# A change to a kernel

A Trainium2 kernel in raw Bass. Each change is traced through the code before it is run; then its result is given, and at the end why.

## The inputs

From the reference program:

~~~python
D_MODEL = 1024
BATCH = 1
SEQ = 512
DEPTH = 2
GRID_W = 64
CTX_LEN = 256
D_FF = 4 * D_MODEL
N_MOD = 6
MLA_HEADS = 8
QK_NOPE = 64
QK_ROPE = 32
QK_DIM = QK_NOPE + QK_ROPE
V_DIM = 64
MLA_WIDTH = MLA_HEADS * V_DIM
Q_LORA = 256
KV_LORA = 128
AXIS_DIM = QK_ROPE // 2
ROPE_THETA = 10000.0
Q_BLOCK = 128
SM_SCALE = 1.0 / math.sqrt(QK_DIM)
CONF_WIDTH = 256
CONF_K = 31
SC_WIDTH = 256
SC_K = 3
MIX_WIDTH = MLA_WIDTH + CONF_WIDTH + SC_WIDTH
Q_END = Q_LORA
KV_START = Q_END
KV_END = KV_START + KV_LORA
ROPE_END = KV_END + QK_ROPE
CONF_END = ROPE_END + 2 * CONF_WIDTH
IN_WIDTH = CONF_END + 3 * SC_WIDTH
EPS = 1e-6
DEPTH_2 = 1
HEAD_DIM = 64
ROPE_DIMS = HEAD_DIM // 4
ROPE_THETA_2 = 500000.0
NORM_EPS = 1e-6
NEG_INF = -1e30
NSA_HEADS = 8
NSA_KV_GROUPS = 2
NSA_Q_PER_KV = NSA_HEADS // NSA_KV_GROUPS
CMP_BLOCK = 32
CMP_STRIDE = 16
CMP_HIDDEN = 256
SLC_BLOCK = 64
SLC_TOPN = 16
FORCE_SCORE = 1e3
WIN = 512
NSA_QBLOCK = 64
DIL_PATTERNS = ((128, 1), (512, 4), (2048, 16))
def setup_inputs(seed=0):
    out = dict(first_inputs(seed))
    for name, value in second_inputs(seed + 1).items():
        if name != "x":
            out[name + "_2"] = value
    return out
def setup_inputs(seed=0):
    import zlib
    import numpy as np
    out = dict(_drawn_inputs(seed))
    spreads = {}
    factors = {'g_q': 4.124,
     'conf_dw_b': 3.534,
     'conf_ln_b': 4.733,
     'norm1_g_2': 4.546,
     'nsa_q_norm_2': 8.0,
     'nsa_k_norm_2': 8.0,
     'cmp_pe_k_2': 6.522,
     'dil_q_norm_2': 8.0,
     'dil_k_norm_2': 8.0,
     'cmp_pe_v_2': 6.922,
     'norm2_g_2': 8.0}
    for name, (base, spread) in spreads.items():
        noise = np.random.default_rng([zlib.crc32(name.encode()), seed]).standard_normal(out[name].shape)
        drawn = base * np.exp(spread * noise) if base else spread * noise
        out[name] = __import__('jax').numpy.asarray(drawn.astype(out[name].dtype))
    for name, factor in factors.items():
        out[name] = (out[name] * factor).astype(out[name].dtype)
    return out
~~~

## The kernel

This version passes the check below. Parts that the changes do not touch are left out, as marked.

~~~python
from contextlib import ExitStack
import numpy as np
import concourse.bass as bass
from concourse import mybir
ALU = mybir.AluOpType
ACT = mybir.ActivationFunctionType
AX = mybir.AxisListType
F32 = mybir.dt.float32
FR = mybir.dt.float32r
U32 = mybir.dt.uint32
EPS = 1e-6
NEG = -1e30
# ... lines 13 to 17 left out
G_PRE, G_POST, G_PRE2, G_POST2, G_Q, G_KV, DW_B, LN_G, LN_B, G_BR, CW, SW, B_MOD = (
    0, 8, 16, 24, 32, 34, 35, 37, 39, 41, 49, 111, 117)
C_N1, C_N2, C_QN, C_KN, C_DQ, C_DK = 0, 8, 16, 17, 20, 23
UW = 16 + 512 + 16 + 256 + 16
Z_KINDS = ["kv", "kr", "q0", "q1", "g0", "a0", "g1", "a1", "h0", "c0", "h1", "c1", "b0", "b1"]
Z2_KINDS = ["kvc0", "kvc1", "q0", "q1", "q2", "q3", "ks", "kw"]
# ... lines 24 to 36 stand in the diff
    "route_evicted": ("qp", "keys", "g_exp", "chosen", "g"),
# ... lines 38 to 44 stand in the diff
    "att_rows": ("row_max", "recip", "o_scaled", "rope_s", "rope_c", "roped", "kr_copy"),
    "mix_rows": ("z_dve", "m_lo", "relu_sq", "act_lo", "down"),
    "head_rows": ("rope_scaled", "rope_sin", "rope_cos", "rope_add", "blocks"),
    "sparse_rows": ("bs_masked", "bs_max", "bs_less", "bs_sum", "bs_recip", "bs_gate", "bs_gated", "bs_ready",
# ... lines 49 to 51 left out
    "choice": ("first8", "rest", "next8", "top", "sums", "less", "halves", "floats", "g_sum", "g_recip", "g_soft",
# ... lines 53 to 64 left out
    def wait_ge(self, name, key):
        if self.k.counting:
            return
        part = PART_OF.get(name, name)
        s = self.k.signals[part]
        value = s.at[name, key]
        if self.seen.get(part, 0) < value:
            self.seen[part] = value
            self.e.wait_ge(s.sem, value)
    def done(self, name, key, step=1):
        part = PART_OF.get(name, name)
        s = self.k.signals.get(part)
        if s is None:
            s = self.k.signals[part] = Signal(self.k.nc.alloc_semaphore(f"s_{part}"), step)
        s.value += step
        assert self.k.counting or s.at[name, key] == s.value, (name, key)
        s.at[name, key] = s.value
        if step == 1:
            self.recent = (name, key)
        return s.sem, step
# ... lines 85 to 92 left out
class Ring:
# ... lines 94 to 98 left out
    def take(self, eng, key, *ends):
        i, before = self.free.pop(0)
        for end in before:
            eng.wait_ge(*end)
        self.at[key] = self.bufs[i]
        if ends:
            self.free.append((i, ends))
        else:
            self.held[key] = i
        return self.bufs[i]
    def give(self, key, *ends):
        self.free.append((self.held.pop(key), ends))
    def of(self, key):
        return self.at.get(key, self.bufs[0])
class Linear:
    def __init__(self, name, nslab, K, ncol, segs, hh, hl, ready, ends, pair=False, order=None):
        self.name, self.nslab, self.K, self.ncol, self.hh, self.hl = name, nslab, K, ncol, hh, hl
        self.segs = segs if callable(segs) else lambda c: segs
        self.ready, self.ends, self.pair, self.order = ready, ends, pair, order or list(range(K))
# ... lines 118 to 140 left out
def memory(k, nc, io):
    base = Room(nc, (nc.sbuf_base + 63) // 64 * 64)
    new = base.tensor
    k.X = new("X", [128, 8, 768])
    k.Y = new("Y", [128, 8, 768])
    k.stage = [new(f"stage{i}", [128, SLAB]) for i in range(2)]
# ... lines 147 to 152 left out
    k.ident = new("ident", [128, 128])
# ... lines 154 to 157 left out
    new = r.tensor
    k.cols = [new(f"cols{i}", [128, 165]) for i in range(2)]
    k.MODs = [new(f"MODs{i}", [128, 48, 2]) for i in range(2)]
    k.mrow = [new(f"mrow{i}", [128, 256]) for i in range(2)]
    k.csil = new("csil", [128, 48])
# ... lines 163 to 168 left out
    new = z.tensor
# ... lines 170 to 173 left out
    k.CH = new("CH", [128, 2, UW])
# ... lines 175 to 180 left out
    new = Room(nc, z.at).tensor
    k.WQ = new("WQ", [128, 2, 768])
    k.WKV = new("WKV", [128, 1024])
    k.V = new("V", [128, 6, 512])
    k.qr = [new(f"QR{i}", [96, 768]) for i in range(2)]
# ... lines 186 to 194 stand in the diff
    k.HL2 = new("HL2", [128, 8, 512], FR)
    after_h2 = s.at
    k.cosN = new("cosN", [128, 512])
    k.sinN = new("sinN", [128, 512])
# ... lines 199 to 201 left out
    new = Room(nc, s.at).tensor
# ... lines 203 to 231 left out
    new = Room(nc, s.at).tensor
# ... lines 233 to 238 left out
    new = Room(nc, s.at).tensor
# ... lines 240 to 245 left out
    new = Room(nc, g.at).tensor
# ... lines 247 to 262 left out
    k.SX = k.X[:, :, 512:768].rearrange("p c (j n) -> p c j n", j=2)
# ... lines 264 to 266 left out
    new = Room(nc, g.at).tensor
    k.AHp = [new(f"AHp{i}", [128, 4, 512], FR) for i in range(2)]
    k.ALp = [new(f"ALp{i}", [128, 4, 512], FR) for i in range(2)]
    k.GR = [new("GR0", [128, 16, 4, 32]), k.GR1]
    k.AR = [new(f"AR{i}", [128, 512]) for i in range(3)]
def plan_slabs(k, io):
    plan = []
    mods = [[("mod", l, s) for s in range(24)] for l in range(2)]
    k.mods = {}
    def put(name, i, src):
        plan.append((name, i, True, src))
    def mod(m):
        plan.append((m[0:2], m[2], False, io["w_mod"][m[1], m[2]]))
    def woven(name, n, src, rest, each):
        for i in range(n):
            put(name, i, src(i))
            now = [rest.pop(0) for _ in range(min(each(i), len(rest)))]
            k.mods[name, i] = now
            for m in now:
                mod(m)
    for m in mods[0][0:8]:
        mod(m)
    for l in range(2):
        rest = mods[0][8:] if l == 0 else []
        woven(("w_in", l), 7, lambda s: io["w_in"][l, s], rest, lambda s: 2)
        woven(("w_o", l), 4, lambda s: io["w_o"][l, s], rest, lambda s: 1)
        rest = mods[1] if l == 0 else []
# ... lines 294 to 320 left out
    k.plan = plan
    k.slab_of = {(name, i): n for n, (name, i, _, _) in enumerate(plan)}
# ... lines 323 to 329 left out
def landed_slab(n):
    return f"slab{n % 2}", n
def sync_send(k, sp, n):
# ... lines 333 to 335 left out
    if n >= 2:
        if k.plan[n - 2][2]:
            sp.wait_ge("slab_lo", n - 2)
        else:
            sp.wait_ge("mod_mm", k.plan[n - 2][0][1:] + (k.plan[n - 2][1],))
    sp.e.dma_start(k.stage[n % 2][:, 0:src.shape[-1]], src).then_inc(*sp.landed(f"slab{n % 2}", n))
def scalar_split(k, act, n):
# ... lines 343 to 346 left out
    act.wait_ge(*landed_slab(n))
    if o >= 2:
        act.wait_ge("chunk", k.slab_end[k.split_at[o - 2]])
    act.e.activation(k.WH[o % 2][:, 0:w], k.stage[n % 2][:, 0:w], ACT.Copy).then_inc(*act.done("slab_hi", n))
def vector_split(k, dve, n):
    if n >= len(k.plan) or not k.plan[n][2] or n <= dve.split_to:
        return
    dve.split_to = n
    w, o = k.plan[n][3].shape[-1], k.ordinal[n]
    dve.wait_ge("slab_hi", n)
    if o >= 2:
        dve.wait_ge("chunk", k.slab_end[k.split_at[o - 2]])
    dve.e.tensor_tensor(k.WL[o % 2][:, 0:w], k.stage[n % 2][:, 0:w], k.WH[o % 2][:, 0:w].bitcast(F32),
                        ALU.subtract).then_inc(*dve.done("slab_lo", n))
def split_views(k, n, K):
    i, w = k.ordinal[n] % 2, k.plan[n][3].shape[-1]
    return (k.WH[i][:, 0:w].rearrange("p (k n) -> p k n", k=K), k.WL[i][:, 0:w].rearrange("p (k n) -> p k n", k=K))
def mod_closes(l, s):
    return [x for x in ([] if s in (0, 8) else [s - 1]) + ([s] if s in (7, 23) else [])]
def tensor_mod(k, pe, l, s):
    n = k.slab_of[("mod", l), s]
    p = k.psum.take(pe, ("mod", l, s))
    w = k.stage[n % 2][:, :].rearrange("p (k n) -> p k n", k=8)
    pe.wait_ge("csil", 0)
    pe.wait_ge(*landed_slab(n))
    for kk in range(8):
        q = 32 * (kk % 4)
        mm = pe.e.matmul(p[q:q + 32, 0:256], k.csil[:, 2 * kk:2 * kk + 32], w[:, kk, :], start=(kk < 4), stop=(kk >= 4),
                         tile_position=(0, q))
    mm.then_inc(*pe.done("mod_mm", (l, s)))
    for q in mod_closes(l, s):
        p = k.psum.of(("mod", l, q))
        pe.wait_ge("mod_row", (l, q))
        for j in range(2):
            mm = pe.e.transpose(p[:, 512 + 128 * j:640 + 128 * j], k.mrow[q % 2][:, 128 * j:128 * j + 128], k.ident[:, :])
        mm.then_inc(*pe.done("mod_col", (l, q)))
        k.psum.give(("mod", l, q), ("mod_set", (l, q)))
def scalar_mod(k, act, l, s):
    scalar_split(k, act, k.slab_of[("mod", l), s] + 1)
    p = k.psum.of(("mod", l, s))
    act.wait_ge("mod_mm", (l, s))
    if (l, s) >= (0, 2):
        act.wait_ge("mod_col", (l, s - 2) if s >= 2 else (l - 1, s + 22))
    act.e.activation(k.mrow[s % 2][:, :], p[:, 0:256], ACT.Copy).then_inc(*act.done("mod_row", (l, s)))
def vector_mod(k, dve, l, s):
    vector_split(k, dve, k.slab_of[("mod", l), s] + 1)
    for q in mod_closes(l, s):
        p, o = k.psum.of(("mod", l, q)), B_MOD + 2 * q
        dve.wait_ge("mod_col", (l, q))
        m = k.MODs[l][:, 2 * q:2 * q + 2, :]
        dve.e.tensor_reduce(m, p[:, 512:768].rearrange("p (c g r) -> p c r g", c=2, g=4)[:, :, 0:2, :], AX.X,
                            ALU.add).then_inc(*dve.done("mod_sum", (l, q)))
        dve.wait_ge("mod_sum", (l, q))
        dve.e.tensor_tensor(
            m, m, k.cols[l][:, o:o + 2].rearrange("p (c v) -> p c v", v=1).broadcast_to([128, 2, 2]),
            ALU.add).then_inc(*dve.done("mod_set", (l, q)))
def vector_scales(k, dve, l, dst, m, g, plus):
    dve.wait_ge("mod_set", (l, 4 * m + 3))
    for v in range(2):
        dve.e.scalar_tensor_tensor(k.AB[:, dst, :, v], k.MODs[l][:, 8 * m:8 * m + 8, v], plus, k.cols[l][:, g:g + 8],
                                   ALU.add, ALU.mult).then_inc(*dve.done("scale", (l, dst, v)))
def tensor_linear(k, pe, L, ring=None):
    ring = ring or k.psum
    for s, g in L.groups():
        if s is not None:
            n = k.slab_of[L.name, s]
            wh, wl = split_views(k, n, L.K)
            mods = list(k.mods[L.name, s])
            pe.wait_ge("slab_lo", n)
        out = {c: ring.take(pe, (L.name, c), *L.ends(c)) for c in g}
        parts = [L.order] if len(g) == 1 else [[kk] for kk in L.order] if L.K == 8 else [L.order[:-1], L.order[-1:]]
        for part in parts:
# ... lines 419 to 421 left out
            for c in g:
                cs = slice(128 * (c % L.per), 128 * (c % L.per) + 128)
                for kk in part:
                    first, last = kk == L.order[0], kk == L.order[-1]
                    pe.wait_ge(*L.ready(kk))
# ... lines 427 to 438 left out
def scalar_linear(k, act, L):
    for s, g in L.groups():
        if s is not None:
            n = k.slab_of[L.name, s]
            mods = list(k.mods[L.name, s])
# ... lines 444 to 451 left out
def vector_linear(k, dve, L):
    for s, g in L.groups():
        if s is not None:
            n = k.slab_of[L.name, s]
            mods = list(k.mods[L.name, s])
# ... lines 457 to 470 left out
def vector_square_sum(k, dve, name, c, a, b):
    t, before = k.TA.of((name, c)), k.TA.of((name, c - 1))
# ... lines 473 to 475 left out
    dve.e.tensor_tensor(t[:, a:b], t[:, a:b], before[:, a:b], ALU.add).then_inc(*dve.done("sq_sum", (name, c)))
def tensor_stat_sum(k, pe, name, segs, ring=None):
# ... lines 478 to 480 left out
    for (s0, sn) in segs:
        mm = pe.e.matmul(p[:, s0:s0 + sn], k.ones[:, :], t[:, s0:s0 + sn], start=True, stop=True)
    mm.then_inc(*pe.done("stat", (name, 7)))
def tensor_stat(k, pe, name, c, n, segs, ring=None):
# ... lines 485 to 489 left out
    for (s0, sn) in segs:
        mm = pe.e.matmul(p[:, s0:s0 + sn], k.ones[:, :], t[:, s0:s0 + sn], start=(c == 0), stop=(c == n - 1))
# ... lines 492 to 502 left out
def scalar_norm_split(k, act, name, n, segs, shift, hh, *free):
    for c in range(n):
        for (s0, sn) in segs:
# ... lines 506 to 513 left out
            else:
                act.e.activation(hh[:, c, z], t[:, z], ACT.Copy).then_inc(*act.done("norm_hi", (name, c, s0)))
def vector_norm_split(k, dve, name, src, segs, scale, shift, hh, hl, *free):
    def low(c):
        t = k.TD.of((name, c))
        for (s0, sn) in segs:
# ... lines 520 to 527 left out
    for c, s in enumerate(src):
        t = k.TD.take(dve, (name, c), ("norm_lo", (name, c)))
        dve.wait_ge("rstd", name)
        for (s0, sn) in segs:
            z = slice(s0, s0 + sn)
            dve.e.scalar_tensor_tensor(t[:, z], s[:, z], scale(c, s0), r[:, z], ALU.mult, ALU.mult).then_inc(
# ... lines 534 to 539 left out
def vector_add_normed(k, dve, name, segs, scale):
    a, b = span(segs)
    r = k.RS.of(name)
    def add(c):
        dve.wait_ge("norm_t", (name, c, segs[-1][0]))
        t = k.TD.of((name, c))
        dve.e.tensor_tensor(k.X[:, c, a:b], k.X[:, c, a:b], t[:, a:b], ALU.add).then_inc(*dve.done("x_new", (name, c)))
    for c in range(8):
        t = k.TD.take(dve, (name, c), ("x_new", (name, c)))
        dve.wait_ge("rstd", name)
        for (s0, sn) in segs:
            z = slice(s0, s0 + sn)
            dve.e.scalar_tensor_tensor(t[:, z], k.Y[:, c, z], scale(c, s0), r[:, z], ALU.mult, ALU.mult).then_inc(
# ... lines 553 to 563 left out
def sync_start(k, sp, io):
    sp.e.dma_start(k.X[:, :, 0:512], io["xT"]).then_inc(*sp.landed("x_lat"))
    sp.e.dma_start(k.X[:, :, 512:768], io["ctxT"]).then_inc(*sp.landed("x_ctx"))
def pool_start(k, pool, io):
    pool.e.dma_start(k.ident[:, :], io["ident"]).then_inc(*pool.landed("ident"))
    pool.e.dma_start(k.ones[:, :], io["ones"]).then_inc(*pool.landed("ones"))
    for i in range(2):
        pool.e.dma_start(k.cols[i][:, :], io["cols"][i]).then_inc(*pool.landed(f"cols{i}"))
# ... lines 572 to 575 left out
    pool.e.dma_start(k.sinM[:, :], io["sinM"]).then_inc(*pool.landed("sinM"))
def vector_start(k, dve):
    dve.e.memset(k.epsc[:, :], EPS).then_inc(*dve.done("eps", 0))
    dve.e.memset(k.csil[:, :], 0.0).then_inc(*dve.done("csil_zeroed", 0))
# ... lines 580 to 585 stand in the diff
    act.wait_ge("eps", 0)
    act.wait_ge("cols0", 0)
    act.wait_ge("cols1", 0)
    act.wait_ge("cT", 0)
    act.wait_ge("csil_zeroed", 0)
    act.e.activation(k.csil[:, 0:16], k.cT[:, :, :].rearrange("p k v -> p (k v)"), ACT.Silu).then_inc(*act.done("csil", 0))
# ... lines 592 to 595 left out
    for c in range(8):
        scalar_square(k, act, ("x", 0), c, k.X[:, c, :], 0, 768)
def tensor_start(k, pe):
    pe.wait_ge("ident", 0)
# ... lines 600 to 619 left out
def scalar_z(k, act, l):
# ... lines 621 to 623 left out
    act.wait_ge("mod_set", (l, 7))
# ... lines 625 to 628 left out
        kind, p = Z_KINDS[c], k.psum.of((L.name, c))
        if kind[0] in "ac":
            continue
        if kind[0] in "gh":
# ... lines 633 to 647 left out
def vector_z(k, dve, l):
# ... lines 649 to 651 left out
    dve.e.memset(k.U[:, :, :], 0.0).then_inc(*dve.done("zeroed", (l, 0)))
    dve.e.memset(k.CH[:, :, :], 0.0).then_inc(*dve.done("zeroed", (l, 1)))
    dve.wait_ge("scale", (l, 0, 1))
    dve.wait_ge("mod_set", (l, 7))
# ... lines 656 to 658 left out
    for c in vector_linear(k, dve, L):
        kind, p = Z_KINDS[c], k.psum.of((L.name, c))
        if kind[0] not in "ac":
# ... lines 662 to 665 left out
        dve.wait_ge("zeroed", (l, 1))
        for (s0, sn) in L.segs(c):
            i = dve.e.tensor_tensor(padded(dst, j, s0, sn), p[:, s0:s0 + sn], g[:, s0:s0 + sn], ALU.mult)
        i.then_inc(*dve.done("z_dve", (l, kind)))
def att_units(l):
    units = []
    for h in range(8):
        units += [(h, 128 * qt, 0, 768) for qt in range(4)]
        if l == 0:
            units += [(h, 512 + 128 * qt, 512, 256) for qt in range(2)]
    return units
def att_behind(l):
# ... lines 678 to 681 left out
        out += [("tap", 1, j, t) for t in range(3)] + [("conv", 6 + j)]
    out += [("center",), ("sq", "conf", 0), ("sq", "conf", 1), ("silu",)]
    out += [("sq", "br4", 0), ("sq", "br4", 1), ("branch", 4)]
    return out + [("sq", "br6", 0), ("sq", "br6", 1), ("branch", 6)]
# ... lines 686 to 692 stand in the diff
        if u is not None:
            yield "scores", u
            scored.append(u)
            if n % per == per - 4 and u[0] + 1 < 8:
                head = [(u[0] + 1, part) for part in range(3)]
        if head:
# ... lines 699 to 717 stand in the diff
    while behind:
        yield "behind", behind.pop(0)
# ... lines 720 to 726 stand in the diff
def att_count(l):
    return 6 if l == 0 else 4
def tensor_att(k, pe, l):
    segs = both(l)
    tensor_stat(k, pe, ("kvn", l), 0, 1, [LAT, CTX])
    for j in range(2):
        tensor_stat(k, pe, ("qn", l), j, 2, segs)
    p = k.psum.take(pe, ("krot", l), ("rope_s", (l, "k")))
    pe.wait_ge("z_act", (l, "kr"))
    pe.wait_ge("rotM", 0)
    pe.e.matmul(p[0:96, 0:512], k.rotM[:, :], k.KR[:, 0:512], start=True, stop=True).then_inc(*pe.done("rot", (l, "k")))
    for tt in range(6):
# ... lines 739 to 741 left out
        pe.e.matmul(p[:, 0:512], k.ZKV[:, 128 * tt:128 * tt + 128],
                    k.WKV[:, :].rearrange("p (h a d) -> p h a d", h=8, a=2)[:, :, 1, :],
                    start=True, stop=True).then_inc(*pe.done("v_mm", (l, tt)))
    for kind, u in att_order(l):
        if kind == "head":
            tensor_head(k, pe, l, *u)
        elif kind == "scores":
            h, q0, k0, kn = u
            p = k.psum.take(pe, ("s", l, u), ("p_exp", (l, u)))
            qb, kb = k.QR.of((l, h)), k.KRr.of((l, h))
            pe.wait_ge("k_head", (l, h))
            pe.wait_ge("kr_copy", l)
            pe.wait_ge("roped", (l, h))
            for (s0, sn) in ([LAT, CTX] if kn == 768 else [(0, 256)]):
                mm = pe.e.matmul(p[:, s0:s0 + sn], qb[:, q0:q0 + 128], kb[:, k0 + s0:k0 + s0 + sn], start=True, stop=True)
            mm.then_inc(*pe.done("scores", (l, u)))
        elif kind == "turn":
            p, pb = k.psum.take(pe, ("t", l, u), ("p_turned", (l, u))), k.Pb.of((l, u))
            pe.wait_ge("p_exp", (l, u))
            for b in range(u[3] // 128):
                mm = pe.e.transpose(p[:, 128 * b:128 * b + 128], pb[:, 128 * b:128 * b + 128], k.ident[:, :])
# ... lines 763 to 789 stand in the diff
            for (s0, sn) in segs:
                for j in range(2):
                    mm = pe.e.matmul(p[:, s0:s0 + sn], k.ones[:, :], k.Y[:, 4 + j, s0:s0 + sn], start=(j == 0), stop=(j == 1))
            mm.then_inc(*pe.done("center", l))
        elif u[0] == "sq" and u[2] == 1:
            tensor_stat(k, pe, (u[1], l), 0, 2, segs)
        elif u[0] == "silu":
# ... lines 797 to 799 left out
    pe.mark(f"att{l}")
    tensor_stat(k, pe, ("att", l), 3, 4, segs)
def tensor_head(k, pe, l, h, part):
    segs = both(l)
    if part == 0:
# ... lines 805 to 807 left out
        for (s0, sn) in (LAT, CTX):
            mm = pe.e.matmul(p[:, s0:s0 + sn], k.WKV[:, 128 * h:128 * h + 128], k.ZKV[:, s0:s0 + sn], start=True, stop=True)
        mm.then_inc(*pe.done("k_mm", (l, h)))
    elif part == 1:
# ... lines 812 to 814 left out
        for (s0, sn) in segs:
# ... lines 816 to 818 left out
        mm.then_inc(*pe.done("q_mm", (l, h)))
    else:
        p = k.psum.take(pe, ("rot", l, h), ("rope_s", (l, h)))
        pe.wait_ge("q_head", (l, h))
        pe.e.matmul(p[0:96, 0:512], k.rotM[:, :], k.QR.of((l, h))[:, 0:512], start=True,
                    stop=True).then_inc(*pe.done("rot", (l, h)))
def scalar_att(k, act, l):
    segs = both(l)
# ... lines 827 to 835 left out
    for tt in range(6):
        act.wait_ge("v_mm", (l, tt))
        act.e.activation(k.V[:, tt, :], k.psum.of(("v", l, tt))[:, 0:512], ACT.Copy).then_inc(*act.done("v", (l, tt)))
    for kind, u in att_order(l):
        if kind == "head":
            h, part = u
            end = ("scores", (l, (h, att_last(l)) + ((512, 256) if l == 0 else (0, 768))))
            if part == 0:
                kb = k.KRr.take(act, (l, h), end)
                act.wait_ge("kr_copy", l)
                act.wait_ge("k_mm", (l, h))
                act.e.activation(kb[0:64, :], k.psum.of(("kh", l, h))[0:64, 0:768],
                                 ACT.Copy).then_inc(*act.done("k_head", (l, h)))
            elif part == 1:
                qb = k.QR.take(act, (l, h), end)
                act.wait_ge("q_mm", (l, h))
                act.e.activation(qb[:, a:b], k.psum.of(("qh", l, h))[0:96, a:b], ACT.Copy,
                                 scale=SM).then_inc(*act.done("q_head", (l, h)))
        elif kind == "scores":
            n = att_count(l) * u[0] + u[1] // 128
            pb = k.Pb.take(act, (l, u), ("turned", (l, u)))
            act.wait_ge("row_max", (l, u))
            act.e.activation(pb[:, 0:u[3]], k.psum.of(("s", l, u))[:, 0:u[3]], ACT.Exp, bias=k.MX[:, 0, n:n + 1],
                             accum_out=k.MX[:, 1, n:n + 1]).then_inc(*act.done("p_exp", (l, u)))
        elif kind == "turn":
            ptb = k.PTb.take(act, (l, u), ("values", (l, u)))
# ... lines 862 to 873 stand in the diff
                act.wait_ge("centered", (l, 1))
            elif u[1] == "br4":
                act.wait_ge("silu", (l, 1))
            else:
                act.wait_ge("conv", (l, 7))
            scalar_square(k, act, (u[1], l), u[2], k.Y[:, c0 + u[2], :], a, b)
        elif u[0] == "silu":
            scalar_rstd(k, act, ("conf", l), 2, 256, segs, k.psum, ("conf_normed", (l, 1)))
            for j in range(2):
                act.wait_ge("conf_normed", (l, j))
                act.e.activation(k.Y[:, 4 + j, a:b], k.Y[:, 4 + j, a:b], ACT.Silu,
                                 bias=k.cols[l][:, LN_B + j:LN_B + j + 1]).then_inc(*act.done("silu", (l, j)))
        elif u[0] == "branch":
            scalar_rstd(k, act, (f"br{u[1]}", l), 2, 256, segs, k.psum, ("branch", (l, u[1])))
    act.mark(f"att{l}")
def vector_att(k, dve, l):
    segs = both(l)
    a, b = span(segs)
    col = k.cols[l]
    n = UW - 32 if l == 0 else 512
    gain = lambda g: (lambda c: col[:, g + c:g + c + 1])
    dve.wait_ge(*z_linear(k, l).end)
    dve.wait_ge("z_act", (l, "b1"))
    vector_norm_in_place(k, dve, ("kvn", l), [k.ZKV[:, :]], [LAT, CTX], gain(G_KV), ("kv_normed", l))
    vector_norm_in_place(k, dve, ("qn", l), [k.ZQ[:, j, :] for j in range(2)], segs, gain(G_Q), ("q_normed", l))
    vector_rope(k, dve, k.KR, ("krot", l), (l, "k"))
    dve.wait_ge("roped", (l, "k"))
    for buf in k.kr:
        i = dve.e.tensor_copy(buf[64:96, :], k.KR[64:96, :])
    i.then_inc(*dve.done("kr_copy", l))
    for kind, u in att_order(l):
        if kind == "head" and u[1] == 2:
            vector_rope(k, dve, k.QR.of((l, u[0])), ("rot", l, u[0]), (l, u[0]))
        elif kind == "scores":
            m = att_count(l) * u[0] + u[1] // 128
# ... lines 909 to 928 stand in the diff
            _, i, j, t = u
            buf, taps, w0 = ((k.U, 31, CW), (k.CH, 3, SW))[i]
            src = buf[:, j, 16 + t - taps // 2:16 + t - taps // 2 + n]
            w = col[:, w0 + taps * j + t:w0 + taps * j + t + 1]
            if t == 0:
                if (i, j) != (0, 0):
                    dve.wait_ge("conv", (l, 3 + 2 * i + j))
                if i == 0:
                    op = dve.e.tensor_scalar(k.ACC[:, 0:n], src, w, col[:, DW_B + j:DW_B + j + 1], ALU.mult, ALU.add)
                else:
                    op = dve.e.tensor_scalar(k.ACC[:, 0:n], src, w, None, ALU.mult)
# ... lines 940 to 953 left out
        elif u[0] == "center":
            dve.wait_ge("center", l)
            for j in range(2):
                dve.e.scalar_tensor_tensor(k.Y[:, 4 + j, a:b], k.psum.of(("center", l))[:, a:b], -1.0 / 256,
                                           k.Y[:, 4 + j, a:b], ALU.mult, ALU.add).then_inc(*dve.done("centered", (l, j)))
        elif u[0] == "silu":
            r = k.RS.of(("conf", l))
            dve.wait_ge("rstd", ("conf", l))
            for j in range(2):
                dve.e.scalar_tensor_tensor(k.Y[:, 4 + j, a:b], k.Y[:, 4 + j, a:b], col[:, LN_G + j:LN_G + j + 1], r[:, a:b],
                                           ALU.mult, ALU.mult).then_inc(*dve.done("conf_normed", (l, j)))
# ... lines 965 to 969 left out
def vector_rope(k, dve, buf, place, key):
    t = k.TD.take(dve, ("rope", key), ("roped", key))
    dve.wait_ge("rot", key)
    dve.e.tensor_tensor(t[0:96, 0:512], k.psum.of(place)[0:96, 0:512], k.sinM[:, :], ALU.mult).then_inc(
        *dve.done("rope_s", key))
    dve.e.tensor_tensor(buf[:, 0:512], buf[:, 0:512], k.cosM[:, :], ALU.mult).then_inc(*dve.done("rope_c", key))
    dve.wait_ge("rope_s", key)
    dve.wait_ge("rope_c", key)
    dve.e.tensor_tensor(buf[:, 0:512], buf[:, 0:512], t[0:96, 0:512], ALU.add).then_inc(*dve.done("roped", key))
# ... lines 979 to 994 left out
    segs = both(l)
# ... lines 996 to 1010 left out
def scalar_mix(k, act, l):
    segs = both(l)
    a, b = span(segs)
    act.wait_end(f"att{l}", "pe", "dve", "act")
    for c in range(4, 8):
        for (s0, sn) in segs:
            z = slice(s0, s0 + sn)
            act.wait_ge("branch", (l, 6))
            act.e.activation(k.HH[:, c, z], k.Y[:, c, z], ACT.Copy).then_inc(*act.done("m_hi", (l, c, s0)))
# ... lines 1020 to 1022 left out
    for c in scalar_linear(k, act, L):
        act.wait_ge("chunk", (L.name, c))
        act.wait_ge("norm_lo", (("att", l), 3))
        act.e.activation(k.Y[:, c, a:b], k.psum.of((L.name, c))[:, a:b], ACT.Copy).then_inc(*act.done("y", (l, c)))
# ... lines 1027 to 1033 left out
    act.wait_ge("mod_set", (l, 23))
    scalar_norm_split(k, act, ("mlp", l), 8, segs, shift_of(k, l, 3), k.HH, L.end)
    for g in range(8):
        U = up_linear(k, l, g)
        for c in scalar_linear(k, act, U):
# ... lines 1039 to 1044 left out
            act.e.activation(k.AHm[:, c, a:b], t[:, a:b], ACT.Copy).then_inc(*act.done("act_hi", (l, g, c)))
        D = down_linear(k, l, g)
        for c in scalar_linear(k, act, D):
            if g == 0:
                act.wait_ge("chunk", (D.name, c))
                act.wait_ge("x_new", (("y", l), 7))
                act.e.activation(k.Y[:, c, a:b], k.psum.of((D.name, c))[:, a:b], ACT.Copy).then_inc(
# ... lines 1052 to 1060 left out
def vector_mix(k, dve, l):
    segs = both(l)
    a, b = span(segs)
    dve.wait_end(f"att{l}", "pe", "act")
    for c in range(4, 8):
        for (s0, sn) in segs:
# ... lines 1067 to 1085 left out
    for g in range(8):
        U = up_linear(k, l, g)
        for c in vector_linear(k, dve, U):
            t = k.TA.of((U.name, c))
            dve.wait_ge("relu", (l, g, c))
            dve.e.tensor_tensor(t[:, a:b], t[:, a:b], t[:, a:b], ALU.mult).then_inc(*dve.done("relu_sq", (l, g, c)))
# ... lines 1092 to 1097 left out
        for c in vector_linear(k, dve, D):
            if g > 0:
                dve.wait_ge("chunk", (D.name, c))
                dve.wait_ge("down0" if g == 1 else "down", (l, g - 1, c))
                dve.e.tensor_tensor(k.Y[:, c, a:b], k.Y[:, c, a:b], k.psum.of((D.name, c))[:, a:b], ALU.add).then_inc(
# ... lines 1103 to 1150 left out
def scalar_rope(k, act, key, step, src):
    n = 31 if key[0] == "kc" else 512
    if step == 1:
# ... lines 1154 to 1156 left out
        act.e.activation(head_rows(k, key), src, ACT.Copy).then_inc(*act.done("rope_raw", key))
# ... lines 1158 to 1164 left out
def vector_rope2(k, dve, key, step):
# ... lines 1166 to 1168 left out
    if step == 2:
# ... lines 1170 to 1172 left out
        dve.e.scalar_tensor_tensor(raw, raw, head_gain(k, key), r[:, 0:n], ALU.mult, ALU.mult).then_inc(
            *dve.done("rope_scaled", key))
    elif step == 3:
# ... lines 1176 to 1178 left out
        dve.e.tensor_tensor(r[:, 0:n], k.psn.of(("rot", key))[:, 0:n], sin, ALU.mult).then_inc(*dve.done("rope_sin", key))
        dve.e.tensor_tensor(raw, raw, cos, ALU.mult).then_inc(*dve.done("rope_cos", key))
        dve.wait_ge("rope_sin", key)
        dve.wait_ge("rope_cos", key)
        dve.wait_ge("kv_zeroed", 3)
# ... lines 1184 to 1193 left out
        for kk in range(8):
# ... lines 1195 to 1240 left out
def scalar_heads(k, act):
# ... lines 1242 to 1245 left out
    for c in scalar_linear(k, act, L):
        p = k.psn.of((L.name, c))
        if c < 2:
            act.wait_ge("chunk", (L.name, c))
            act.e.activation(k.KVC[:, c, :], p[:, 0:512], ACT.Copy).then_inc(*act.done("kvc", c))
# ... lines 1251 to 1258 left out
    for tt in range(4):
# ... lines 1260 to 1262 left out
        act.e.activation(k.VSW[tt], k.psn.of(("v2a", 0, tt))[:, 0:256], ACT.Copy).then_inc(*act.done("vsw", tt))
        scalar_compress(k, act, 3 + tt)
    act.mark("compress")
    for c in scalar_linear(k, act, gate_linear(k)):
# ... lines 1267 to 1269 left out
        act.e.activation(k.GT[:, :, :], k.psn.of("gates")[:, 0:96].rearrange("p (t x) -> p t x", t=4),
                         ACT.Copy).then_inc(*act.done("gate", 0))
def vector_heads(k, dve):
# ... lines 1273 to 1275 left out
    dve.e.tensor_scalar(k.cols2[:, C_QN:C_QN + 1], k.cols2[:, C_QN:C_QN + 1], 0.125, None,
                        ALU.mult).then_inc(*dve.done("cols_scaled", 0))
    dve.e.tensor_scalar(k.cols2[:, C_DQ:C_DQ + 3], k.cols2[:, C_DQ:C_DQ + 3], 0.125, None,
                        ALU.mult).then_inc(*dve.done("cols_scaled", 1))
    dve.e.memset(k.KS[:, :, :], 0.0).then_inc(*dve.done("kv_zeroed", 0))
    dve.e.memset(k.KW[:, :, :], 0.0).then_inc(*dve.done("kv_zeroed", 1))
    dve.e.memset(k.KCM[:, :, :], 0.0).then_inc(*dve.done("kv_zeroed", 2))
    dve.e.memset(k.VCM[:, :], 0.0).then_inc(*dve.done("kv_zeroed", 3))
# ... lines 1284 to 1297 left out
    dve.e.memset(k.pc[0], 0.0).then_inc(*dve.done("pc_zeroed", 0))
# ... lines 1299 to 1330 left out
    elif i in (5, 6):
        tensor_rope(k, pe, ("kc",), i - 3)
def scalar_compress(k, act, i):
# ... lines 1334 to 1339 left out
    elif i == 2:
        for kv in range(2):
            act.wait_ge("hidt_mm", kv)
            act.e.activation(k.HID[:, kv, :, 0:62],
                             k.psn.of(("hidt", kv))[:, 0:128].rearrange("p (a b) -> p a b", a=2)[:, :, 0:62],
                             ACT.Copy).then_inc(*act.done("hid", kv))
    elif i == 3:
# ... lines 1347 to 1349 left out
        act.e.activation(k.kz[64:128, 0:31], p[64:128, 31:62], ACT.Copy).then_inc(*act.done("kz", 0))
# ... lines 1351 to 1353 left out
    elif i in (4, 5, 6):
# ... lines 1355 to 1367 left out
    elif i in (5, 6):
        vector_rope2(k, dve, ("kc",), i - 3)
def nsa_order():
    yield [("block_scores", 0)]
    units = [(qt, h) for qt in range(4) for h in range(8)]
    scored, turned = [], []
# ... lines 1374 to 1479 left out
def tensor_nsa(k, pe, piece):
    for kind, u in piece:
# ... lines 1482 to 1502 left out
        elif kind == "turn":
            nb, p, pb = u[0] + 1, k.psw.take(pe, ("nt", u), ("ns_turned", u)), k.NPb.of(u)
# ... lines 1505 to 1508 left out
        else:
            qt, h = u
            nb, ptc, ptb = qt + 1, k.PTC.of(qt), k.NPTb.of(u)
# ... lines 1512 to 1523 left out
def scalar_nsa(k, act, piece):
    for kind, u in piece:
# ... lines 1526 to 1542 left out
        elif kind == "turn":
            n = 256 * (u[0] + 1)
            ptb = k.NPTb.take(act, u, ("no_mm", u))
# ... lines 1546 to 1555 left out
    for kind, u in piece:
# ... lines 1557 to 1608 left out
def dil_order():
    scored, turned = [], []
# ... lines 1611 to 1691 left out
def tensor_dil(k, pe, piece):
    for kind, u in piece:
        hp, a, j = u
        if kind == "scores":
# ... lines 1696 to 1698 left out
            for g in range(3):
                o = p[:, 0:512] if g == 0 else p[:, 384 + 128 * g:512 + 128 * g]
                kk = k.KD[hp][:, g, j, :] if g == 0 else k.KD[hp][:, g, j, STRIDED[a]]
# ... lines 1702 to 1709 left out
        else:
            o, ptb = k.psn.take(pe, ("do", u), ("yd", u)), k.DPTb.of(u)
# ... lines 1712 to 1718 left out
def scalar_dil(k, act, piece):
    for kind, u in piece:
# ... lines 1721 to 1726 left out
        elif kind == "turn":
            ptb = k.DPTb.take(act, u, ("do_mm", u))
# ... lines 1729 to 1735 left out
    for kind, u in piece:
# ... lines 1737 to 1862 left out
    for kind, tt, i in pieces:
# ... lines 1864 to 1887 left out
    for kind, tt, i in pieces:
# ... lines 1889 to 1925 left out
    for kind, tt, i in pieces:
# ... lines 1927 to 1947 left out
            dve.e.tensor_tensor(k.CAND[:, h, :, :], sa, sb, ALU.add).then_inc(*dve.done("sums", (tt, h)))
# ... lines 1949 to 1995 left out
    for kind, tt, i in pieces:
# ... lines 1997 to 2015 left out
    for kind, tt, i in pieces:
# ... lines 2017 to 2274 left out
    k.psum = ring(k.ps)
    k.psw, k.psn = ring(k.ps[0:2]), ring([p[:, z:z + 512] for p in k.ps[2:4] for z in (0, 512)])
    k.TA, k.TD, k.RS = ring(k.ta), ring(k.td), ring(k.rs)
    k.G2, k.KRr, k.QR = ring(k.g2), ring(k.kr), ring(k.qr)
    k.Pb, k.PTb, k.OT = ring(k.pb), ring(k.ptb), ring(k.ot)
# ... lines 2280 to 2359 left out
def lay_out(a):
# ... lines 2361 to 2367 left out
    cols = []
# ... lines 2369 to 2371 left out
        cols.append(np.concatenate([columns(a[n][l]) for n in ("g_pre_mix", "g_post_mix", "g_pre_mlp", "g_post_mlp", "g_q", "g_kv",
                                                              "conf_dw_b", "conf_ln_g", "conf_ln_b", "g_branch")]
                                   + [cw, sw, columns(a["b_mod"][l])], 1))
# ... lines 2375 to 2394 left out
    half = lambda s: list(range(s, s + 64))
# ... lines 2396 to 2435 left out
    io = {n: nc.dram_tensor(f"in_{n}", v.shape, F32, kind="ExternalInput").ap() for n, v in arrays.items()}
# ... lines 2437 to 2452 left out
~~~

## The check

Each version is built for the chip and then run in the instruction-level simulator with its race detector on. The run must end, and the outputs must be finite and agree with the reference within bounds. A version can fail by a data race, a semaphore race, a deadlock, NaN or inf, wrong values, a read of memory that it has not written, or a refusal by the build. The simulator fills memory that was never written with NaN and refuses most reads of bytes that still belong to an earlier tile.

## Change 1, to the kernel above

~~~diff
--- before.py
+++ after.py
@@ -24,13 +24,13 @@
 NAT = [slice(128 * i, 128 * i + 128) for i in range(4)]
 STRIDED = [slice(a, 512, 4) for a in range(4)]
 PART_OF = {event: part for part, events in {
-    "att_products": ("k_mm", "q_mm", "v_mm", "rot", "scores", "turned", "values", "pair", "center"),
+    "att_products": ("k_mm", "q_mm", "v_mm", "rot", "scores", "turned", "values", "pair", "turned_sums", "center"),
     "sparse_products": ("hid_mm", "hidt_mm", "kz_mm", "vcm_mm", "gate_mm", "bones", "rot2", "bs_mm", "bt_mm", "ns_mm", "nt_mm", "no_mm"),
     "dilated_products": ("ds_mm", "dt_mm", "do_mm"),
     "route_products": ("keys_mm", "chosen_mm", "g_mm"),
     "mod_products": ("mod_mm", "mod_col"),
     "rms_rows": ("square", "rstd_ln", "rstd"),
-    "att_evicted": ("k_head", "q_head", "v", "p_exp", "p_turned", "att", "silu"),
+    "att_evicted": ("k_head", "q_head", "v", "p_exp", "p_turned", "o_out", "sum_rows", "silu"),
     "heads_evicted": ("kvc", "rope_raw", "rope_sq", "rope_ln", "rope_rstd", "vsw", "gate_rows", "gate", "dv", "hid_rows", "hid", "kz", "vcm"),
     "sparse_evicted": ("bs_exp", "ptc", "ns_exp", "ns_turned", "yn"),
     "dilated_evicted": ("mg", "ds_exp", "ds_turned", "yd"),
@@ -38,7 +38,7 @@
     "mix_evicted": ("z_act", "m_hi", "y", "relu", "act_hi", "down0"),
     "peer_evicted": ("gelu", "w_hi", "pd0"),
     "merge_evicted": ("y_hi", "um_hi"),
-    "zeros": ("eps", "csil_zeroed", "zeroed", "kv_zeroed", "pc_zeroed", "kd_zeroed"),
+    "zeros": ("eps", "csil_zeroed", "fold", "zeroed", "kv_zeroed", "pc_zeroed", "kd_zeroed"),
     "scaled": ("scale", "cols_scaled", "mod_sum", "mod_set"),
     "normed": ("norm_t", "norm_lo", "x_new", "sq_sum", "kv_normed", "q_normed", "branch"),
     "convolved": ("tap", "conv", "centered", "conf_normed"),
@@ -186,9 +186,10 @@
     k.kr = [new(f"KRr{i}", [96, 768]) for i in range(2)]
     k.pb = [new("Pb", [128, 768])] + k.g2
     k.ptb = [new(f"PTb{i}", [128, 768]) for i in range(2)]
-    k.ot = [new(f"OT{i}", [128, 6, 128]) for i in range(2)]
+    k.ot = [new(f"OT{i}", [128, 768]) for i in range(2)]
     k.MX = new("MX", [128, 2, 64])
-    k.ACC = new("ACC", [128, UW])
+    k.ACC = new("ACC", [128, UW - 32])
+    k.fold = new("fold", [128, 64])
     s = Room(nc, base.at)
     new = s.tensor
     k.HH2 = new("HH2", [128, 8, 512], FR)
@@ -580,6 +581,8 @@
     dve.wait_ge("eps", 0)
     for name in ("cols0", "cols1", "cols2", "cosM", "sinM", "x_lat", "x_ctx"):
         dve.wait_ge(name, 0)
+    dve.wait_ge("ident", 0)
+    dve.e.tensor_tensor(k.fold[:, :], k.ident[:, 0:64], k.ident[:, 64:128], ALU.add).then_inc(*dve.done("fold", 0))
     for s in range(8):
         vector_mod(k, dve, 0, s)
 def scalar_start(k, act):
@@ -686,7 +689,7 @@
 def att_order(l):
     units, behind = att_units(l), att_behind(l)
     per = len(units) // 8
-    scored, turned, pairs, head, done = [], [], [], [], 0
+    scored, turned, outs, pairs, head, done = [], [], [], [], [], 0
     for part in range(3):
         yield "head", (0, part)
     for n, u in enumerate(units + [None, None, None]):
@@ -699,19 +702,27 @@
             yield "head", head.pop(0)
         if behind:
             yield "behind", behind.pop(0)
-        if pairs:
-            yield "pair", pairs.pop(0)
+        ended = pairs.pop(0) if pairs else None
+        if ended is not None:
+            yield "pair", ended
+        if outs:
+            out = outs.pop(0)
+            yield "out", out
+            if out % 2 == 1:
+                pairs.append(out // 2)
         if len(scored) > 2 or (u is None and scored):
             yield "turn", scored[0]
             turned.append(scored.pop(0))
         if len(turned) > 1 or (u is None and turned):
             v = turned.pop(0)
             yield "values", v
-            if v[0] % 2 == 1 and v[1] == units[-1][1]:
-                pairs.append(v[0] // 2)
+            if v[1] == units[-1][1]:
+                outs.append(v[0])
         for _ in range(1 if l == 0 else 2):
             if behind:
                 yield "behind", behind.pop(0)
+        if ended is not None:
+            yield "scaled", ended
         if u is None and not behind:
             yield "att_sq", done
             done += 1
@@ -720,7 +731,9 @@
     while done < 3:
         yield "att_sq", done
         done += 1
+    yield "out", 7
     yield "pair", 3
+    yield "scaled", 3
     yield "att_sq", 3
 def att_last(l):
     return 640 if l == 0 else 384
@@ -763,27 +776,44 @@
             mm.then_inc(*pe.done("turned", (l, u)))
         elif kind == "values":
             h, q0, k0, kn = u
-            if h % 2 == 0 and q0 == 0:
-                k.psum.take(pe, ("o", l, h // 2))
-            o, o0, nb = k.psum.of(("o", l, h // 2)), 512 * (h % 2) + q0 // 2, kn // 128
-            ptb = k.PTb.of((l, u))
+            if q0 == 0:
+                k.psum.take(pe, ("o", l, h))
+            o, nb, ptb = k.psum.of(("o", l, h)), kn // 256, k.PTb.of((l, u))
             pe.wait_ge("p_turned", (l, u))
             pe.wait_ge("v", (l, 5))
             for b in range(nb):
-                mm = pe.e.matmul(o[:, o0:o0 + 64], ptb[:, 128 * b:128 * b + 128],
-                                 k.V[:, k0 // 128 + b, 64 * h:64 * h + 64], start=(b == 0), stop=(b == nb - 1))
+                for half in range(2):
+                    t = nb * half + b
+                    mm = pe.e.matmul(o[64 * half:64 * half + 64, q0:q0 + 128], k.V[:, k0 // 128 + t, 64 * h:64 * h + 64],
+                                     ptb[:, 128 * t:128 * t + 128], start=(b == 0), stop=(b == nb - 1),
+                                     tile_position=(0, 64 * half))
             mm.then_inc(*pe.done("values", (l, u)))
-            if h % 2 == 1 and q0 == att_last(l):
-                k.psum.give(("o", l, h // 2), ("o_scaled", (l, h)))
+            if q0 == att_last(l):
+                k.psum.give(("o", l, h), ("o_out", (l, h)))
         elif kind == "pair":
-            p, ot = k.psum.take(pe, ("pair", l, u), ("att", (l, u))), k.OT.of((l, u))
-            pe.wait_ge("o_scaled", (l, 2 * u + 1))
-            for q in range(att_count(l)):
-                mm = pe.e.transpose(p[:, 128 * q:128 * q + 128], ot[:, q, :], k.ident[:, :])
+            p = k.psum.take(pe, ("pair", l, u), ("o_scaled", (l, u)))
+            pe.wait_ge("fold", 0)
+            pe.wait_ge("o_out", (l, 2 * u + 1))
+            for (s0, sn) in segs:
+                for half in range(2):
+                    mm = pe.e.matmul(p[64 * half:64 * half + 64, s0:s0 + sn], k.fold[:, :],
+                                     k.OT.of((l, 2 * u + half))[:, s0:s0 + sn], start=True, stop=True,
+                                     tile_position=(0, 64 * half))
             mm.then_inc(*pe.done("pair", (l, u)))
+            p, nq = k.psum.take(pe, ("sums", l, u), ("sum_rows", (l, u))), att_count(l)
+            pe.wait_ge("recip", (l, 2 * u + 1))
+            for q in range(nq):
+                for half in range(2):
+                    n = nq * (2 * u + half) + q
+                    mm = pe.e.matmul(p[64 * half:64 * half + 64, 128 * q:128 * q + 128],
+                                     k.MX[:, 1, n:n + 1].broadcast_to([128, 64]), k.ident[:, :], start=True, stop=True,
+                                     tile_position=(0, 64 * half))
+            mm.then_inc(*pe.done("turned_sums", (l, u)))
         elif kind == "att_sq":
             if u > 0:
                 tensor_stat(k, pe, ("att", l), u - 1, 4, segs)
+        elif kind != "behind":
+            continue
         elif u[0] == "center":
             p = k.psum.take(pe, ("center", l), ("centered", (l, 1)))
             pe.wait_ge("conv", (l, 5))
@@ -862,12 +892,19 @@
             act.wait_ge("turned", (l, u))
             act.e.activation(ptb[:, 0:u[3]], k.psum.of(("t", l, u))[:, 0:u[3]],
                              ACT.Copy).then_inc(*act.done("p_turned", (l, u)))
+        elif kind == "out":
+            ot = k.OT.take(act, (l, u), ("pair", (l, u // 2)))
+            act.wait_ge("values", (l, att_units(l)[att_count(l) * (u + 1) - 1]))
+            act.e.activation(ot[:, a:b], k.psum.of(("o", l, u))[:, a:b], ACT.Copy).then_inc(*act.done("o_out", (l, u)))
         elif kind == "pair":
-            act.wait_ge("pair", (l, u))
-            act.e.activation(k.Y[:, u, a:b], k.psum.of(("pair", l, u))[:, a:b], ACT.Copy).then_inc(*act.done("att", (l, u)))
+            t = k.TA.take(act, ("sums", l, u), ("o_scaled", (l, u)))
+            act.wait_ge("turned_sums", (l, u))
+            act.e.activation(t[:, a:b], k.psum.of(("sums", l, u))[:, a:b], ACT.Copy).then_inc(*act.done("sum_rows", (l, u)))
         elif kind == "att_sq":
-            act.wait_ge("att", (l, u))
+            act.wait_ge("o_scaled", (l, u))
             scalar_square(k, act, ("att", l), u, k.Y[:, u, :], a, b)
+        elif kind != "behind":
+            continue
         elif u[0] == "sq":
             c0 = {"conf": 4, "br4": 4, "br6": 6}[u[1]]
             if u[1] == "conf":
@@ -909,20 +946,15 @@
             dve.wait_ge("scores", (l, u))
             dve.e.tensor_reduce(k.MX[:, 0, m:m + 1], k.psum.of(("s", l, u))[:, 0:u[3]], AX.X, ALU.max,
                                 negate=True).then_inc(*dve.done("row_max", (l, u)))
-        elif kind == "values" and u[1] == att_last(l):
-            h, nq = u[0], att_count(l)
-            if h % 2 == 0:
-                k.OT.take(dve, (l, h // 2), ("pair", (l, h // 2)))
-            ot, o = k.OT.of((l, h // 2)), k.psum.of(("o", l, h // 2))
-            mx = k.MX[:, 1, nq * h:nq * h + nq]
-            dve.wait_ge("values", (l, u))
-            dve.e.reciprocal(mx, mx).then_inc(*dve.done("recip", (l, h)))
-            dve.wait_ge("recip", (l, h))
-            dve.e.tensor_tensor(
-                ot[:, 0:nq, 64 * (h % 2):64 * (h % 2) + 64],
-                o[:, 512 * (h % 2):512 * (h % 2) + 64 * nq].rearrange("p (q d) -> p q d", d=64),
-                mx.rearrange("p (q d) -> p q d", d=1).broadcast_to([128, nq, 64]),
-                ALU.mult).then_inc(*dve.done("o_scaled", (l, h)))
+        elif kind == "out":
+            mx = k.MX[:, 1, att_count(l) * u:att_count(l) * (u + 1)]
+            dve.wait_ge("p_exp", (l, att_units(l)[att_count(l) * (u + 1) - 1]))
+            dve.e.reciprocal(mx, mx).then_inc(*dve.done("recip", (l, u)))
+        elif kind == "scaled":
+            dve.wait_ge("pair", (l, u))
+            dve.wait_ge("sum_rows", (l, u))
+            dve.e.tensor_tensor(k.Y[:, u, a:b], k.psum.of(("pair", l, u))[:, a:b], k.TA.of(("sums", l, u))[:, a:b],
+                                ALU.mult).then_inc(*dve.done("o_scaled", (l, u)))
         elif kind != "behind":
             continue
         elif u[0] == "tap":
~~~

### Trace

1. Hunks in order.
 - PART_OF: `turned_sums` joins att_products (PE). `att` becomes `o_out`, `sum_rows` (ACT). `fold` joins zeros (DVE).
 - memory: OT becomes [128,768], the same bytes. ACC shrinks from 816 to 784 columns. `fold` [128,64] is added after it.
 - vector_start: DVE waits for `ident`, then writes fold.
 - att_order: new items `out` and `scaled`. `pair` moves one trip later.
 - tensor_att: values are made as [dims, queries] in two key halves. The `o` PSUM slot is held per head. `pair` takes two slots, "pair" and "sums".
 - scalar_att: `out` copies o to OT. `pair` copies sums to TA. att_sq waits for `o_scaled`.
 - vector_att: `out` takes the reciprocal of the sums. `scaled` multiplies into Y.

2. Is the values arithmetic right? For kn=768, nb=3 and t=3*half+b covers 0..5. For kn=256, nb=1, t is 0 and 1, and V tiles are 4 and 5. lhsT is V [128,64], rhs is ptb [128,128], and out is 64 partitions at 64*half with `tile_position=(0, 64 * half)`, matching its start partition. The two halves open groups in one bank, but in different quadrants. The Trainium skill's PSUM page gives first_mm a zero region of bank × written quadrants, so neither half clears the other. q0=512 and 640 fall in the second bank, 0..384 in the first. This holds.

3. fold[p,j] is 1 where p mod 64 = j, so `k.fold` as lhsT adds the two halves. The result for head 2u+half lands at partitions 64*half, as Y chunk u needs. Each pair matmul spans at most 512 columns. The sums matmul has lhsT = MX column broadcast to [128,64] and rhs = ident, giving out[j,q]=1/sum[q] in every row. The column index nq*(2u+half)+q matches `m = att_count(l) * u[0] + u[1] // 128`.

4. Who could overwrite fold before layer 1? Offsets in its room: 6144+4096+12288+6144+6144+3072+6144+6144+512+3136 = 53824, so fold is at 53824..54080. HH and HL, if they share that start, need 2×24576=49152 and end below it. Where HH, HL and AHm are allocated is left out, so this stays open. The net growth is 128 bytes; the total cannot be formed from the printed lines.

5. ACC: n is at most UW-32=784, so the printed tap operands fit. ident is waited for before fold. fold's reader has `pe.wait_ge("fold", 0)`. The reciprocal follows `p_exp` of the head's last unit, and sums matmuls wait for `recip` of the odd head, which on the DVE semaphore is counted after the even one. OT is written after `values` of the head's last unit and reused after `pair`. These accesses are covered.

6. Slot order, layer 0. `ring(k.ps)` has four slots (ps[0:2] and ps[2:4]). A take pops the oldest and waits for its ends. Units are 6 per head, 48 in all. Turn of unit j comes in trip j+2 and values of unit j in trip j+3. The last values of head h come in trip 6h+8, its out in 6h+9, and the pair of an odd h in 6h+10. The layer 0 pairs inside the unit loop come in trips 16, 28 and 40.
 In trip 6h+9 values starts the next head and holds a slot for o, leaving three in rotation at the pair trip.

7. Trip 16: head parts come at n%6 = 2,3,4, so part 2 (rot) falls here. Takes: scores x, rot y, pair z, sums x (waits `p_exp` of this trip's scores, which ACT does before pair), turn y (waits `rope_s`, which DVE does at head). Next trip's scores takes z and waits `o_scaled`; DVE reaches `scaled` at the end of trip 16. The behind items here are taps, with no PE work. No cycle here, and trip 28 is the same.

8. Trip 40: which behind items fall here? Items go two per trip, item 2n before the pair and 2n+1 after values. The count is 2×(31+1) for conf plus 2×(3+1) for the short conv = 72. The first conv lines are left out, but 31 taps and conv keys 4..7 fit the printed waits `3 + 2 * i + j`. Then center=72, sq conf 73 and 74, silu 75, sq br4 76 and 77, branch4 78, sq br6 79 and 80, branch6 81. So trip 40 has ("sq","br6",1) before the pair and ("branch",6) after values. Head 7's parts come in trips 38, 39, 40, so rot is here as well.

9. PE in trip 40, three slots x,y,z free: scores takes x, rot takes y, and tensor_stat(br6, c=0) takes z. Pair takes x (waits `p_exp`, met) and sums takes y (waits `rope_s`, met). Then turn of unit 38 takes its slot. The body of tensor_stat is left out, so both ways of freeing z need a look.
 (a) The stat slot is held until its last part. Free is then [x,y] after sums, and turn takes x, last used by pair, so PE waits `o_scaled` (0,2).
 (b) The stat slot went straight back with an end. Turn takes z and waits for ACT's read of the statistic, made in scalar_rstd.

10. Can case (a) be met? DVE issues o_scaled at `scaled`, which att_order yields after the second behind item, here branch 6. That item needs the rstd of br6 (the DVE body is not printed, but it normalises by what scalar_rstd produces, whose slot ends at `branch`). ACT makes that rstd at ("branch",6), after its own "turn" item, where it sits on `act.wait_ge("turned", (l, u))` for unit 38. PE has not issued that transpose, as it is waiting at the take. PE waits on DVE, DVE on ACT, ACT on PE: a closed cycle.

11. Case (b): PE waits for scalar_rstd's read, ACT reaches it only past its "turn", and that waits for `turned`. Again a cycle, of two engines. Could the old order meet it? There the h=5 pair came in trip 39 with one take, and trip 40 took scores, rot, stat and turn, so turn reused the scores slot, freed by `p_exp`. The extra slot for sums and the one-trip delay bring the cycle about.

12. Could ACT be freed earlier in trip 40? Its sum_rows comes before turn and only needs turned_sums, which PE issues before blocking. This lets sum_rows finish but does not release x, since `o_scaled` is DVE's. Layer 1 has items three per trip, so branch6 falls in trip 27 and the pair in 28; the collision is layer 0's.

13. Weighing: the arithmetic and operands look right. fold's overlay and the space total are open on unseen lines. The cycle in trip 40 comes from fixed program orders on the three engines, so no timing avoids it. The remaining doubt is the unprinted part of att_behind and of tensor_stat. The forecast is a deadlock in layer 0's attention.

Verdict before the run: it deadlocks (chance of passing: 14 in 100).

### Result

The version deadlocked.

~~~text
DeadlockException: Deadlock detected!
simulate(): machine quiescent with 47 timeline(s) still parked — deadlock:
  core 0 I-1813: parked on SemWait { wait: SyncWait { sync_type: semaphore, id: 113, ant_name: Some("s_att_evicted"), wait_mode: sem_ge_imm, wait_value: Some(109), wait_reg: None }, receive_overhead_ns: 29 }
  core 0 I-19942: parked on SemWait { wait: SyncWait { sync_type: semaphore, id: 103, ant_name: Some("s_att_products"), wait_mode: sem_ge_imm, wait_value: Some(148), wait_reg: None }, receive_overhead_ns: 8 }
  core 0 I-23542: parked on SemWait { wait: SyncWait { sync_type: semaphore, id: 110, ant_name: Some("s_rms_rows"), wait_mode: sem_ge_imm, wait_value: Some(25), wait_reg: None }, receive_overhead_ns: 7 }
[cut]
~~~

## Trying a fix

The cycle closes one trip before steps 8 to 11 place it. Counted by `att_order(0)`, `s_att_evicted` 109 is `o_out` (0,5), `s_att_products` 148 is `q_mm` (0,7), and `s_rms_rows` 25 is likely the br4 `rstd`. The list is cut there.
Trip 38 returns head 5's o slot with `("o_out", (l, h))`; ("sq","br4",1) then takes a slot. In trip 39 scores takes the next, so `q_mm`'s take likely gets the o slot. PE waits for `o_out`; ACT reaches `out` only past `q_mm`. DVE waits for ACT.
The late `yield "out", out` sets it off. A repair must put `out` before any later take. Yielding it directly after the last values does so everywhere; it also moves the pair to trip 39, clear of step 9's trip 40.

~~~diff
--- before.py
+++ after.py
@@ -690,5 +690,5 @@
     units, behind = att_units(l), att_behind(l)
     per = len(units) // 8
-    scored, turned, outs, pairs, head, done = [], [], [], [], [], 0
+    scored, turned, pairs, head, done = [], [], [], [], 0
     for part in range(3):
         yield "head", (0, part)
@@ -706,9 +706,4 @@
         if ended is not None:
             yield "pair", ended
-        if outs:
-            out = outs.pop(0)
-            yield "out", out
-            if out % 2 == 1:
-                pairs.append(out // 2)
         if len(scored) > 2 or (u is None and scored):
             yield "turn", scored[0]
@@ -718,5 +713,7 @@
             yield "values", v
             if v[1] == units[-1][1]:
-                outs.append(v[0])
+                yield "out", v[0]
+                if v[0] % 2 == 1:
+                    pairs.append(v[0] // 2)
         for _ in range(1 if l == 0 else 2):
             if behind:
@@ -732,5 +729,4 @@
         yield "att_sq", done
         done += 1
-    yield "out", 7
     yield "pair", 3
     yield "scaled", 3
~~~

Each o slot's end now precedes every later take. Pairs fall in trips 15, 27 and 39, where no o slot is held; pair, sums, turn and values use four different slots before `scaled`. Layer 1's trips 11, 19 and 27 fit likewise, and the last pair has three free slots. Head 7's `out` comes in the last trip. What remains is the unseen stat and TA handling, and whether `fold` survives until layer 1. These risks look moderate. Chance of passing: 83 in 100.

The patched version passed the check.

The run confirms the cycle is gone; no chip ran it. The patch cures it, giving up `out`'s one-trip delay. "must put `out` before any later take" overstates: for the cycle that ran, before trip 39's `qh` take suffices. "four different slots" is false in layer 0: mod (0,21) holds one, so values reuses pair's slot and waits for `o_scaled`. "three free slots": two there, if the statistic holds its slot, a left-out line. Closing mod 21 earlier would clear trip 39 alone: three slots would then rotate beside o, and the trip 40 cycle of steps 9 to 11 would close if the statistic holds its slot. That was not run.

## Why change 1 failed

`take` waits for the slot's last reader, and PE, ACT and DVE all follow `att_order`, so that reader must not stand behind an item that needs the take. Before the change DVE freed the o slot by `o_scaled` in the last values item, trip 38. `woven` leaves mod (0,21) open until s=22, so beside o two slots rotate. The takes for `qh` and for the statistic stand in left-out lines; the two counts in the messages fit them. A chip would hang too: the Trainium skill's hang page names unsatisfiable waits as a cause.

The trace in hindsight. Right outcome, wrong cause: the run stops in trip 39, before the trip 40 cycle of steps 9 to 11.

Step 6, "leaving three in rotation", is false: two, since mod (0,21) holds one. So step 7's "pair z, sums x" is really pair x, sums y, and turn takes x and waits for `o_scaled`. "Next trip's scores takes z and waits `o_scaled`" is false as well: it takes y and waits for `sum_rows`. That trip still has no cycle. Step 9's "three slots x,y,z free" is also two. Step 11's "turn reused the scores slot" is false: in the old order it reused rot's slot. Its last sentence does not explain the cycle that ran, which comes from `o_out` on ACT standing after "head".

Step 10's cycle needs three rotating slots. With two, if the statistic holds its slot, trip 40 would block sooner, though this was not run: sums takes pair's slot and waits for that pair's own `o_scaled`, which needs `turned_sums`. Step 12's "which PE issues before blocking" would then be false too. The patched version has no pair in trip 40: that pair and its "scaled" fall in trip 39, after branch 4 and before br6's statistic. Steps 8 to 10 rested on unprinted bodies. The passing run shows no damage from step 4's fold overlay, but the allocation stays unprinted.

To carry over. When a change gives a ring slot back on another engine's event, count every slot held across the phase, including those taken in an earlier phase, and run the takes after each release until that slot is taken again. The releasing item must precede, in that engine's order, anything that needs the take which gets that slot.
